# Two-layer modulated network with S5 and SSD mixers and Strassen-style MLPs

A Trainium2 kernel in Tile, and a series of changes to it. Each change is traced through the code, then its result is given.

The kernel runs two layers, an S5 mixer with a gated unit and an SSD mixer, each followed by an MLP and each stage behind a modulated RMS norm. Most weights are loaded into `raw` tiles, split by the scalar and vector engines into a high and a low part, and multiplied in three matmuls per term (`mm3`) that accumulate in a PSUM bank. The MLPs work on 2 × 2 blocks with seven products: the up half treats sixteen row pairs and stores its blocks in `bscr`, and the down half walks seven products of eight steps. Generators such as `s5_uproj` and `s5_main` interleave independent work in code order. Dependencies between tile accesses order the engines and the DMA queues, and each tag of a pool has a fixed number of slots that a tile takes at its first write.

## The inputs

The reference program's inputs, by name, type and shape:

~~~text
x: float32 [1, 1024, 1024]
c: float32 [1, 1024]
ada_w: float32 [2, 1024, 6144]
ada_b: float32 [2, 6144]
norm_mix_g: float32 [2, 1024]
norm_mlp_g: float32 [2, 1024]
mlp_w1: float32 [2, 1024, 4096]
mlp_w2: float32 [2, 4096, 1024]
s5_w_in: float32 [1, 1024, 1024]
s5_lambda_re: float32 [1, 64, 64]
s5_lambda_im: float32 [1, 64, 64]
s5_log_dt: float32 [1, 64]
s5_b_re: float32 [1, 64, 64, 16]
s5_b_im: float32 [1, 64, 64, 16]
s5_c_re: float32 [1, 64, 16, 64]
s5_c_im: float32 [1, 64, 16, 64]
s5_d: float32 [1, 1024]
s5_w_glu: float32 [1, 1024, 2048]
s5_b_glu: float32 [1, 2048]
m2_w_in: float32 [1, 1024, 5152]
m2_conv_w: float32 [1, 4, 3072]
m2_conv_b: float32 [1, 3072]
m2_dt_bias: float32 [1, 32]
m2_a_log: float32 [1, 32]
m2_d: float32 [1, 32]
m2_norm_g: float32 [1, 2048]
m2_w_out: float32 [1, 2048, 1024]
final_norm_g: float32 [1024]
~~~

## The kernel

This version passes the check below. Parts that the changes do not touch are left out, as marked.

~~~python
import math
import struct
from contextlib import ExitStack
from types import SimpleNamespace
import concourse.bass as bass
import concourse.tile as tile
from concourse import mybir
from concourse.masks import make_identity
from concourse._compat import with_exitstack
F32 = mybir.dt.float32
F32R = mybir.dt.float32r
I32 = mybir.dt.int32
AF = mybir.ActivationFunctionType
ALU = mybir.AluOpType
PSUM = bass.MemoryType.PSUM
DRAM = bass.MemoryType.DRAM
P = 128
D = 1024
L = 1024
HT = 512
KT = D // P
EARLY = 5
DOWN = "b11", "t3", "t2", "b22", "t1", "t4", "b21"
UPS = 14
EPS = 1e-5
MAGIC = 12582912.0
TWO_PI = 6.283185
C_ADAB = 0
C_GMIX = 96
C_GMLP = 112
C_GFIN = 128
C_BGLU = 136
C_CONVW = 152
C_CONVB = 248
C_D = 272
C_NG = 288
C_N = 304
def bits(v):
    return struct.unpack("I", struct.pack("f", v))[0]
def unbits(v):
    return struct.unpack("f", struct.pack("I", v))[0]
def half_of(half):
    return slice(half * HT, half * HT + HT)
def blk(i, n=P):
    return slice(i * n, i * n + n)
def psum(K):
    K.turn += 1
    i = K.turn % (6 if K.wide else 4)
    if i >= 4:
        return K.pw.tile([P, 512], F32, tag="pw", name="pd")
    return (K.ps if i < 2 or not K.psb else K.psb).tile([P, 512], F32, tag="ps", name="pd")
def psw(K):
    return K.pw.tile([P, 512], F32, tag="pw", name="pm")
def tmp(K, name):
    return K.tmp.tile([P, 512], F32, tag="t", bufs=6, name=name)
def split(K, hi, lo, src):
    K.nc.scalar.copy(hi, src)
    K.nc.vector.tensor_tensor(lo, src, hi.bitcast(F32), op=ALU.subtract)
def unit(K, src, n=1024):
    return unit_of(K, unit_raw(K, src, n), n)
def unit_raw(K, src, n=1024):
    raw = K.raw.tile([P, 1024], F32, tag="raw", name="raw")[:, 0:n]
    K.nc.sync.dma_start(raw, src)
    return raw
def unit_of(K, raw, n=1024):
    K.wturn = (K.wturn + 1) % len(K.wring)
    wt = K.wring[K.wturn]
    hi = wt.tile([P, 1024], F32R, tag="whi", name="whi")[:, 0:n]
    lo = wt.tile([P, 1024], F32R, tag="wlo", name="wlo")[:, 0:n]
    split(K, hi, lo, raw)
    return hi, lo
def unit_ring(K, *pools):
    K.wring, K.wturn = list(pools), -1
def mm3(K, ps, terms, start=True, stop=True, more=False):
    n = len(terms)
    for i, (wh, wl, xh, xl) in enumerate(terms):
        K.nc.tensor.matmul(ps, wh, xh, start=start and i == 0, stop=False, skip_group_check=more)
        K.nc.tensor.matmul(ps, wh, xl, start=False, stop=False, skip_group_check=more)
        K.nc.tensor.matmul(ps, wl, xh, start=False, stop=stop and i == n - 1, skip_group_check=more)
def project(K, u, h, half, p=None, ks=range(KT)):
    p = p or psum(K)
    wh, wl = u
    terms = [(wh[:, blk(k)], wl[:, blk(k)], *h[k][half]) for k in ks]
    mm3(K, p, terms, ks[0] == 0, ks[-1] == KT - 1)
    return p
def rsqrt(K, y, v):
    V = K.nc.vector
    n = v.shape[1]
    i = K.tmp.tile([P, n], I32, tag="rsi", name="rsi")
    t = K.tmp.tile([P, n], F32, tag="rst", name="rst")
    V.tensor_scalar(i, v.bitcast(I32), 1, None, op0=ALU.logical_shift_right)
    V.tensor_scalar(i, i, -1, 0x5F3759DF, op0=ALU.mult, op1=ALU.add)
    yy = i.bitcast(F32)
    for _ in range(3):
        V.scalar_tensor_tensor(t, yy, -0.5, yy, op0=ALU.mult, op1=ALU.mult)
        V.tensor_tensor(t, t, v, op=ALU.mult)
        V.scalar_tensor_tensor(y, t, 1.5, yy, op0=ALU.add, op1=ALU.mult)
        yy = y
def pss(K):
    return K.pss.tile([P, 512], F32, tag="pss", name="pn")
def spread(K, y, bank=pss):
    pb = bank(K)
    for j in range(4):
        K.nc.tensor.matmul(pb[:, blk(j)], y[:, j:j + 1].to_broadcast([P, P]), K.ident, start=True, stop=True)
    return pb
def rstd_half(K, xs, bank=pss, between=lambda: None):
    nc = K.nc
    ss = tmp(K, "ss")
    for k, xa in enumerate(xs):
        if k == 0:
            nc.scalar.activation(ss, xa, AF.Square)
        else:
            sq = tmp(K, "sq")
            nc.scalar.activation(sq, xa, AF.Square)
            nc.vector.tensor_tensor(ss, ss, sq, op=ALU.add)
    pt = pss(K)
    for j in range(4):
        nc.tensor.matmul(pt[:, j:j + 1], ss[:, blk(j)], K.ones, start=True, stop=True)
    v = K.tmp.tile([P, 4], F32, tag="rsv", name="rsv")
    nc.vector.tensor_scalar(v, pt[:, 0:4], 1.0 / D, EPS, op0=ALU.mult, op1=ALU.add)
    y = K.tmp.tile([P, 4], F32, tag="rsy", name="rsy")
    rsqrt(K, y, v)
    between()
    return spread(K, y, bank)
def rstd_first(K, x, load):
    nc = K.nc
    pr = [psw(K), psw(K)]
    for k in range(KT):
        load(k)
        for f in range(2):
            sq = tmp(K, "sq")
            nc.scalar.activation(sq, x[k][f], AF.Square)
            nc.tensor.matmul(pr[f][0:1], K.ones, sq, start=k == 0, stop=k == KT - 1)
    pt = columns(K, pr, 8)
    v = K.tmp.tile([P, 8], F32, tag="rfv", name="rfv")
    nc.vector.tensor_scalar(v, pt[:, 0:8], 1.0 / D, EPS, op0=ALU.mult, op1=ALU.add)
    y = K.tmp.tile([P, 8], F32, tag="rfy", name="rfy")
    rsqrt(K, y, v)
    return [spread(K, y[:, f * 4:f * 4 + 4], psw) for f in range(2)]
def norm_steps(K, x, half, each, bank, order):
    nc = K.nc
    ss = K.br.tile([P, HT], F32, tag="ss", name="ss", bufs=1)
    for n, k in enumerate(order):
        if n == 0:
            nc.scalar.activation(ss, x[k][half], AF.Square)
        else:
            sq = tmp(K, "sq")
            nc.scalar.activation(sq, x[k][half], AF.Square)
# ... lines 149 to 154 left out
    v = K.tmp.tile([P, 4], F32, tag="rsv", name="rsv")
    nc.vector.tensor_scalar(v, pt[:, 0:4], 1.0 / D, EPS, op0=ALU.mult, op1=ALU.add)
    y = K.tmp.tile([P, 4], F32, tag="rsy", name="rsy")
# ... lines 158 to 162 left out
    for k in order:
        each(k, pb)
        yield
def norm_tile(K, x, h, pb, G, sh):
    t = tmp(K, "nt")
    K.nc.vector.scalar_tensor_tensor(t, x, G, pb, op0=ALU.mult, op1=ALU.mult)
    shift_split(K, t, h, sh)
def shift_split(K, t, h, sh):
    hi, lo = h
    K.nc.scalar.activation(hi, t, AF.Identity, bias=sh)
    K.nc.vector.scalar_tensor_tensor(lo, t, sh, hi.bitcast(F32), op0=ALU.add, op1=ALU.subtract)
def h_tile(K, k, half, s, dtype=F32R):
    nm = f"h{k}{half}{'hl'[s]}"
    return K.hp.tile([P, HT], dtype, tag=nm, name=nm)
def h_half(K, h, half):
    for k in range(KT):
        h[k][half] = (h_tile(K, k, half, 0), h_tile(K, k, half, 1))
def h_new():
    return [[None, None] for _ in range(KT)]
def x_tiles(pool, order=range(KT)):
    x = h_new()
    for k in order:
        for f in range(2):
            x[k][f] = pool.tile([P, HT], F32, tag=f"x{k}{f}", name=f"x{k}{f}")
    return x
def x_load(K, x, src, ks=range(KT)):
    for k in ks:
        for f in range(2):
            K.nc.sync.dma_start(x[k][f], src[k, :, half_of(f)])
def together(main, other, ratio):
    for _ in main:
        for _ in range(ratio):
            next(other, None)
def drain(gen):
    for _ in gen:
        pass
def mod_rows(K, pool, c):
    nc = K.nc
    t = K.raw.tile([P, 1024], F32, tag="raw", name="craw")
    nc.sync.dma_start(t, c.to_broadcast([P, D]))
    K.cond = pool.tile([P, D], F32, name="cond")
    nc.scalar.activation(K.cond, t, AF.Tanh, scale=0.5)
    nc.vector.scalar_tensor_tensor(K.cond, K.cond, 1.0, t, op0=ALU.add, op1=ALU.mult)
def mod_setup(K):
    nc = K.nc
    cc, tc = K.tmp.tile([P, 8], F32, tag="cc", name="cc"), K.tmp.tile([P, 8], F32, tag="ct", name="ct")
    nc.sync.dma_start(cc, K.io.ccol)
    nc.scalar.activation(tc, cc, AF.Tanh, scale=0.5)
    K.condc = K.const.tile([P, 8], F32, name="condc")
    nc.vector.scalar_tensor_tensor(K.condc, tc, 1.0, cc, op0=ALU.add, op1=ALU.mult)
    K.mod = K.const.tile([P, 96], F32, name="mod")
    K.G = K.const.tile([P, 32], F32, name="G")
def mod_block(K, ada, i, j):
    nc = K.nc
    o = i * 48 + j * 8
    acc = K.tmp.tile([P, 8], F32, tag="macc", name="macc")
    for k in range(8):
        mod_dot(K, ada[i, j * 8 + k], acc[:, k:k + 1])
        if k < 7:
            yield
    m = K.mod[:, o:o + 8]
    nc.vector.scalar_tensor_tensor(
        m, acc, 0.5, K.cst[:, C_ADAB + o:C_ADAB + o + 8], op0=ALU.mult, op1=ALU.add
    )
    if j in (1, 4):
        s = i * 2 + (j == 4)
        g0 = (C_GMLP if j == 4 else C_GMIX) + i * 8
        nc.vector.scalar_tensor_tensor(
            K.G[:, s * 8:s * 8 + 8], m, 1.0, K.cst[:, g0:g0 + 8], op0=ALU.add, op1=ALU.mult
        )
    yield
def mod_dot(K, w, acc):
    pool, bufs = (K.adap, K.nada) if K.adap else (K.raw, 4)
    r = pool.tile([P, 1024], F32, tag="ada" if K.adap else "raw", name="ada", bufs=bufs)
    K.nc.sync.dma_start(r, w)
    K.nc.vector.scalar_tensor_tensor(r, r, 1.0, K.cond, op0=ALU.mult, op1=ALU.mult, accum_out=acc)
def columns(K, rows, n):
    nc = K.nc
    row = K.wt.tile([P, 1024], F32, tag="whi", name="row")
    for f, r in enumerate(rows):
        nc.scalar.copy(row[0:1, half_of(f)], r[0:1])
    pt = pss(K)
    for j in range(n):
        nc.tensor.matmul(pt[:, j:j + 1], row[0:1, blk(j)], K.ones[0:1], start=True, stop=True)
    return pt
def mod_shift(K, w):
    nc = K.nc
    rows = [psum(K), psum(K)]
    for k in range(KT):
        r = K.adap.tile([P, 1024], F32, tag="ada", name="ada", bufs=K.nada)
        nc.sync.dma_start(r, w[k])
        for f in range(2):
            nc.tensor.matmul(
                rows[f][0:1], K.condc[:, k:k + 1], r[:, half_of(f)], start=k == 0, stop=k == KT - 1
            )
        yield
    pt = columns(K, rows, 8)
    nc.vector.scalar_tensor_tensor(
        K.mod[:, 0:8], pt[:, 0:8], 0.5, K.cst[:, C_ADAB:C_ADAB + 8], op0=ALU.mult, op1=ALU.add
    )
def mod_gate(K, ada, k):
    V = K.nc.vector
    acc = K.tmp.tile([P, 1], F32, tag="mac1", name="mac1")
    mod_dot(K, ada[0, 16 + k], acc)
    m = K.mod[:, 16 + k:17 + k]
    V.scalar_tensor_tensor(m, acc, 0.5, K.cst[:, C_ADAB + 16 + k:C_ADAB + 17 + k], op0=ALU.mult, op1=ALU.add)
    V.tensor_scalar(K.g1h[:, k:k + 1], m, 0.5, None, op0=ALU.mult)
def mods(K, ada, i, js):
    for j in js:
        yield from mod_block(K, ada, i, j)
def modv(K, i, j):
    return K.mod[:, i * 48 + j * 8:i * 48 + j * 8 + 8]
def up_save(K, x, half, save):
    for k in range(KT):
        K.nc.gpsimd.dma_start(save[k, :, half_of(half)], x[k][half])
def up_first(K, x, G, sh, save):
    nc, V = K.nc, K.nc.vector
# ... lines 280 to 289 left out
def up_second(K, pan, pool, x, G, sh, save):
    nc, V = K.nc, K.nc.vector
    def panel(nm):
        return [
            tuple(pool.tile([P, HT], F32R, tag=f"{nm}{j}{s}", name=f"{nm}{j}{s}") for s in "hl") for j in range(4)
        ]
# ... lines 296 to 299 left out
    dsh = K.tmp.tile([P, 4], F32, tag="dsh", name="dsh")
# ... lines 301 to 329 left out
    yield
def of_pair(m):
    i = m // 2 * 4 + m % 2
    return i, i + 2
class Up:
    def __init__(self, K, w1, bscr, sscr, cscr):
        self.K, self.w1, self.bscr, self.sscr, self.cscr = K, w1, bscr, sscr, cscr
    def bank(self, m):
        K = self.K
        return (K.ps if m % 4 < 2 else K.psb).tile([P, 512], F32, tag="ps", name="px")
    def second_bank(self):
        return self.K.pw.tile([P, 512], F32, tag="pw", name="pv")
    def product(self, p, u, o, panel, start):
        w = [a[:, o:o + HT] for a in u]
        mm3(self.K, p, [(w[0][:, blk(j)], w[1][:, blk(j)], *panel[j]) for j in range(4)], start, more=True)
    def held(self, p, name, to=None):
        t = tmp(self.K, name)
        if to is None:
            self.K.nc.scalar.copy(t, p)
        else:
            self.K.nc.vector.tensor_tensor(t, to, p, op=ALU.add)
        return t
    def act(self, t, p=None, on_act=False):
        nc = self.K.nc
        if p is not None:
            nc.vector.tensor_tensor(t, t, p, op=ALU.add)
        if on_act:
            nc.scalar.activation(t, t, AF.Relu)
            nc.scalar.activation(t, t, AF.Square)
        else:
            nc.vector.scalar_tensor_tensor(t, t, 0.0, t, op0=ALU.max, op1=ALU.mult)
        return t
    def put(self, nm, m, t):
        self.K.nc.gpsimd.dma_start(self.bscr[DOWN.index(nm)][m // 2][m % 2], t)
    def minus(self, nm, m, a, b, to=None):
        t = to if to is not None else self.K.to.tile([P, HT], F32, tag="tt", name="tt", bufs=4)
        self.K.nc.vector.tensor_tensor(t, a, b, op=ALU.subtract)
        self.put(nm, m, t)
        return t
    def early(self, m, pan):
        nc = self.K.nc
        u0 = unit(self.K, self.w1[of_pair(m)[0]])
        X, Z = self.bank(m), self.second_bank()
        self.product(X, u0, 0, pan.b11, True)
        s1 = self.held(X, "s1")
        nc.gpsimd.dma_start(self.sscr[m], s1)
        self.product(Z, u0, HT, pan.b21, True)
        nc.gpsimd.dma_start(self.cscr[m], self.act(self.held(Z, "s1z", s1), None, True))
    def rows(self, m, pool, late):
        K, V, g = self.K, self.K.nc.vector, SimpleNamespace()
        r0, r1 = [unit_raw(K, self.w1[i]) for i in of_pair(m)]
        g.u0 = unit_of(K, r0) if late else None
        a22 = pool.tile([P, 1024], F32R, tag="br", name="a22", bufs=2)
        g.a22 = a22[:, 0:HT], a22[:, HT:]
        split(K, *g.a22, r1[:, HT:])
        V.tensor_tensor(r1[:, HT:], r1[:, 0:HT], r1[:, HT:], op=ALU.add)
        V.tensor_tensor(r1[:, 0:HT], r0[:, 0:HT], r1[:, 0:HT], op=ALU.subtract)
        V.tensor_tensor(r0[:, 0:HT], r1[:, HT:], r0[:, 0:HT], op=ALU.subtract)
        V.tensor_tensor(r0[:, HT:], r0[:, HT:], r0[:, 0:HT], op=ALU.subtract)
        g.u1 = unit_of(K, r0)
        g.u2 = unit_of(K, r1)
        return g
    def pair(self, m, g, pan, ahead):
        K = self.K
        X = self.bank(m)
        if g.u0:
            s = None
            self.product(X, g.u0, 0, pan.b11, True)
            b12 = self.held(X, "s1")
            Z = self.second_bank()
            self.product(Z, g.u0, HT, pan.b21, True)
        else:
            s, b12 = tmp(K, "s"), tmp(K, "b12")
            K.nc.sync.dma_start(s, self.sscr[m])
            K.nc.sync.dma_start(b12, self.cscr[m])
        self.product(X, g.u1, 0, pan.t2, not g.u0)
        s2 = self.held(X, "s2", s)
        W = self.second_bank()
        self.product(W, g.u2, 0, pan.t3, True)
        s7 = self.held(W, "s7", s)
        if g.u0:
            self.act(b12, Z)
        ahead()
        self.product(X, g.u2, HT, pan.t1, False)
        b21 = self.act(s7, X, not g.u0)
        self.put("b21", m, b21)
        self.product(W, g.a22, 0, pan.t4, False)
        b22 = self.act(s2, W, not g.u0)
        self.put("b22", m, b22)
        self.minus("t3", m, b22, b12)
        self.product(X, g.u1, HT, pan.b22, False)
        if s is None:
            b11 = tmp(K, "r")
            K.nc.scalar.activation(b11, X, AF.Relu)
            self.act(b11)
        else:
            b11 = self.act(s, X, True)
        self.put("b11", m, b11)
        t1 = self.minus("t1", m, b12, b11, b12)
        t2 = self.minus("t2", m, b22, t1)
        self.minus("t4", m, b21, t2)
def mlp_down(K, pool, x, bscr, w2, gate, xscr, mid, extra):
    nc, V = K.nc, K.nc.vector
    held = [h_tile(K, p % 8, 0, p // 8, F32) for p in range(16)]
    A11, A12, A21, A22 = range(4)
    def block(s, a, i):
        return w2[s, i, :, a * 256:a * 256 + 256].rearrange("i p c -> p i c")
    def raw_w(q, s, after):
        if q == 0:
            for j in range(2):
                if after is not None:
                    nc.scalar.copy(held[2 * s + j][:, 0:1], after)
                d = held[2 * s + j].rearrange("p (i c) -> p i c", i=2)
                nc.sync.dma_start(d, block(s, A11, slice(2 * j, 2 * j + 2)))
            return None
        raws = []
        for a in ((A21,), (A22,), (A12,), (A21, A22), (A22,), (A12,))[q - 1]:
            t = K.raw.tile([P, 1024], F32, tag="raw", name="raw")
            nc.sync.dma_start(t.rearrange("p (i c) -> p i c", i=4), block(s, a, slice(0, 4)))
            raws.append(t)
        return raws
    def raw_b(q, s):
        if q == 0:
            t = K.raw.tile([P, 1024], F32, tag="raw", name="br")
        else:
            t = (K.wz, pool)[s // 2 % 2].tile([P, 1024], F32, tag="br", name="br", bufs=2)
        t = t.rearrange("p (a t) -> p a t", a=2)
        nc.sync.dma_start(t, bscr[q][s].rearrange("a p t -> p a t"))
        return t
    def split_w(q, s, raw):
        wt = K.wring[(K.wturn + 1) % len(K.wring)]
        hd = held[2 * s:2 * s + 2]
        if q == 4:
            V.tensor_tensor(raw[0], raw[0], raw[1], op=ALU.add)
        if q > 2:
            return unit_of(K, raw[0])
        K.wturn = (K.wturn + 1) % len(K.wring)
        hi = wt.tile([P, 1024], F32R, tag="whi", name="whi")
        lo = wt.tile([P, 1024], F32R, tag="wlo", name="wlo")
# ... lines 469 to 475 left out
        return hi, lo
    def split_w3(s, raw):
        for j in range(2):
            c = half_of(j)
            V.tensor_tensor(raw[:, c], raw[:, c], held[2 * s + j], op=ALU.subtract)
    def split_b(s, t):
        b = []
        for j in range(2):
            k = (2 * s + j) % 8
            b.append((h_tile(K, k, 1, 0), h_tile(K, k, 1, 1)))
            split(K, *b[j], t[:, j])
        return b
    steps = [(q, s) for q in range(7) for s in range(8)]
    raws, ready = {}, {}
    def load(n, after=None):
        if n < len(steps):
            raws[n] = raw_w(*steps[n], after), raw_b(*steps[n])
    def prepare(n):
        if n < len(steps):
            q, s = steps[n]
            w, b = raws.pop(n)
            if q == 3:
                split_w3(s, w[0])
            ready[n] = split_w(q, s, w), split_b(s, b)
    def evacuate(q, i, p):
        def add(m, f):
            V.scalar_tensor_tensor(x[m][f], p, gate[:, m:m + 1], x[m][f], op0=ALU.mult, op1=ALU.add)
        a, b = 2 * i, 2 * i + 1
        for m, f in (
            ((a, 1),), ((b, 0), (b, 1)), ((b, 1),), ((a, 0),), ((b, 0), (a, 0)), ((b, 1),), ((a, 1),)
        )[q]:
            add(m, f)
    def banks(q):
        if q in (0, 6):
            return [(K.ps if i < 2 else K.psb).tile([P, HT], F32, tag="ps", name="py") for i in range(4)]
        if q in (1, 3, 5):
            return [psw(K) if i < 3 else pss(K) for i in range(4)]
# ... lines 513 to 517 left out
    X = None
    back = [(k, 1) for k in range(0, KT, 2)] + [(k, f) for k in range(1, KT, 2) for f in range(2)]
    back += [(k, 0) for k in range(0, KT, 2)]
    for n, (q, s) in enumerate(steps):
# ... lines 522 to 531 left out
        if s == 0:
            X = X if q == 4 or q == 2 else banks(q)
            if q == 0:
                first = X
            if q in (2, 4):
                X = first
# ... lines 538 to 547 left out
        if q == 4 and s == 7:
            norms = mid(0, lambda K: K.ps.tile([P, 512], F32, tag="ps", name="pn"), range(KT))
# ... lines 550 to 571 left out
    drain(norms)
def accumulate(K, us, a, f, m, x, gate, to=None):
    p = psum(K)
    wh, wl = us[m // 2]
    o = (m % 2) * 4
    mm3(K, p, [(wh[:, blk(o + k)], wl[:, blk(o + k)], *a[f, k]) for k in range(4)])
    o = (to or x)[m][f]
    K.nc.vector.scalar_tensor_tensor(o, p, gate[:, m:m + 1], x[m][f], op0=ALU.mult, op1=ALU.add)
def exp_acc(K, pool, x, n, minus_one=False):
    V = K.nc.vector
    def T(nm, dt=F32):
        return pool.tile([P, n], dt, tag=f"ea_{nm}{n}", bufs=1, name=f"ea_{nm}")
    xc, k, r, p, ki = T("xc"), T("k"), T("r"), T("p"), T("ki", I32)
    e = T(f"e{int(minus_one)}")
    V.tensor_scalar(xc, x, -87.0, 88.0, op0=ALU.max, op1=ALU.min)
    V.tensor_scalar(k, xc, 1.4426950408889634, MAGIC, op0=ALU.mult, op1=ALU.add)
    V.tensor_scalar(k, k, MAGIC, None, op0=ALU.subtract)
    V.scalar_tensor_tensor(r, k, -0.693359375, xc, op0=ALU.mult, op1=ALU.add)
    V.scalar_tensor_tensor(r, k, 2.12194440e-4, r, op0=ALU.mult, op1=ALU.add)
    fact = [1.0 / math.factorial(i) for i in range(9)]
    V.tensor_scalar(p, r, fact[8], fact[7], op0=ALU.mult, op1=ALU.add)
    for i in range(6, 0, -1):
        V.tensor_tensor(p, p, r, op=ALU.mult)
        V.tensor_scalar(p, p, fact[i], None, op0=ALU.add)
    V.tensor_tensor(p, p, r, op=ALU.mult)
    V.tensor_scalar(k, k, 127.0, None, op0=ALU.add)
    V.tensor_copy(ki, k)
    V.tensor_scalar(ki, ki, 23, None, op0=ALU.logical_shift_left)
    s = ki.bitcast(F32)
    V.tensor_tensor(p, p, s, op=ALU.mult)
    V.tensor_tensor(e, p, s, op=ALU.add)
    if not minus_one:
        return e
    m1 = T("m1")
    V.scalar_tensor_tensor(m1, s, -1.0, p, op0=ALU.add, op1=ALU.add)
    return e, m1
def sines(K, out, t, turn, bias, u):
    V = K.nc.vector
    V.tensor_scalar(u, t, turn, MAGIC, op0=ALU.add, op1=ALU.add)
    V.scalar_tensor_tensor(u, u, MAGIC, t, op0=ALU.subtract, op1=ALU.subtract)
    K.nc.scalar.activation(out, u, AF.Sin, bias=bias, scale=-TWO_PI)
def s5_tables(K, keep, pool, Lm):
    nc, V, S = K.nc, K.nc.vector, SimpleNamespace()
    def T(nm, n=64):
        return pool.tile([P, n], F32, name=nm, tag=nm, bufs=1)
    def KT_(nm, n=64):
        return keep.tile([P, n], F32, name=nm, tag=nm, bufs=1)
# ... lines 619 to 646 left out
    mag = pool.tile([P, 64, 9], F32, name="mag", tag="mag", bufs=1)
# ... lines 648 to 653 left out
    it = pool.tile([P, 132], I32, name="iti", tag="iti", bufs=1)
# ... lines 655 to 657 left out
    ph = pool.tile([P, 64, 9], F32, name="ph", tag="ph", bufs=1)
# ... lines 659 to 665 left out
    for nm in "12":
        r = keep.tile([P, 64, 9], F32, name="R" + nm, tag="R" + nm, bufs=1)
        u = pool.tile([P, 64, 9], F32, name="su", tag="su", bufs=1)
# ... lines 669 to 698 left out
def s5_front(K, S, pool, outp, m):
    nc, V, io = K.nc, K.nc.vector, K.io
    def TT(o, a, b, op):
        V.tensor_tensor(o, a, b, op=op)
    def T(shape, tag, bufs=1):
        return pool.tile(shape, F32, name=tag, tag=tag, bufs=bufs)
    BC = T([P, 4, 8, 16], "BC", 2)
# ... lines 706 to 716 left out
    def cplx(out, X, Y1, Y2, qs):
        sh = [P, 4, 16, 8]
        t = T(sh, "ct")
        out = out[:, qs]
        TT(out, X[:, 0, qs].unsqueeze(3).to_broadcast(sh), Y1[:, qs].unsqueeze(2).to_broadcast(sh), ALU.mult)
        TT(t, X[:, 1, qs].unsqueeze(3).to_broadcast(sh), Y2[:, qs].unsqueeze(2).to_broadcast(sh), ALU.mult)
        TT(out, out, t, ALU.add)
    R1, R2 = [r[:, gs, :] for r in S.R]
    G = SimpleNamespace()
    G.ET = outp.tile([P, 8, 16, 8], F32, name="ET", tag="ET", bufs=2)
    G.Fa = outp.tile([P, 8, 16, 8], F32, name="Fa", tag="Fa", bufs=3)
# ... lines 728 to 737 left out
    kp = K.raw.tile([P, 1024], F32, tag="raw", name="kp")[0:16].rearrange("p (t g h) -> p t g h", t=8, g=8)
# ... lines 739 to 757 left out
def s5_back(K, S, G, pool, outp, m):
    nc, V = K.nc, K.nc.vector
    def T(shape, tag, bufs=1):
        return pool.tile(shape, F32, name=tag, tag=tag, bufs=bufs)
    def O(shape, tag, bufs=2):
        return outp.tile(shape, F32, name=tag, tag=tag, bufs=bufs)
    M = T([P, 1024], "M")
    nc.gpsimd.dma_start(M, K.kscr[m % 2][:, :, 0:1024].rearrange("h s x -> (h s) x"))
    G.M = O([P, 8, 16, 8], "Mp")
    nc.scalar.copy(G.M, M.rearrange("p (t g h) -> p g h t", t=8, g=8))
    G.Fb = O([P, 8, 16, 8], "Fb")
    nc.gpsimd.dma_start(G.Fb[0:64], G.Fa[64:128])
    nc.gpsimd.dma_start(G.Fb[64:128], G.Fa[0:64])
    G.E = O([P, 8, 192], "E")
    for qd in range(2):
        qs = blk(qd, 4)
        pe = pss(K)
        for g in range(4):
            nc.tensor.transpose(pe[:, blk(g)], G.ET[:, qd * 4 + g].rearrange("p h s -> p (h s)"), K.ident)
        pe3 = pe.rearrange("p (g s) -> p g s", g=4)
        nc.scalar.copy(G.E[:, qs, 0:128], pe3)
        nc.scalar.copy(G.E[:, qs, 128:192], pe3[:, :, 0:64])
    t, u = T([P, 8, 128], "tph"), T([P, 8, 128], "su")
    for g in range(8):
        nc.scalar.activation(t[:, g, :], S.iota[:, 0:128], AF.Identity, scale=S.phi[:, m * 8 + g:m * 8 + g + 1])
    V.tensor_scalar(u, t, MAGIC, None, op0=ALU.add)
    V.scalar_tensor_tensor(u, u, MAGIC, t, op0=ALU.subtract, op1=ALU.subtract)
    nc.scalar.activation(t, u, AF.Abs)
    G.co, G.si = [], []
    for qd in range(2):
        qs = blk(qd, 4)
        co, si = O([P, 4, 128], "co", 3), O([P, 4, 128], "si", 3)
        nc.scalar.activation(si, u[:, qs], AF.Sin, scale=S.nsgn)
        nc.scalar.activation(co, t[:, qs], AF.Sin, scale=-TWO_PI, bias=S.quarter)
        G.co.append(co)
        G.si.append(si)
def s5_uproj(K, h, w):
    nc = K.nc
    ahead = unit(K, w[0])
    for m in range(KT):
        u = ahead
        if m < KT - 1:
            ahead = unit(K, w[m + 1])
        us = K.raw.tile([P, 1024], F32, tag="raw", name="us").rearrange("p (s c) -> p s c", s=8)
        for f in range(2):
            p = project(K, u, h, f)
            nc.scalar.copy(us[:, :, blk(f, 64)], p.rearrange("p (c s) -> p s c", s=8))
            if f == 0:
                yield
        nc.scalar.dma_start(K.uscr[m], us)
        yield
def s5_main(K, S, G, outp, m):
    nc, V = K.nc, K.nc.vector
    def TT(o, a, b, op):
        V.tensor_tensor(o, a, b, op=op)
    def quad(t):
        return t.rearrange("p (g c) -> p g c", g=4)
    U = outp.tile([P, 8, 128], F32, tag="U", name="U", bufs=2)
    nc.sync.dma_start(U, K.uscr[m].rearrange("(g h) s c -> (h s) g c", h=16))
    for qd in range(2):
        g0 = m * 8 + qd * 4
        qs = blk(qd, 4)
        p1, p2 = psw(K), psw(K)
        for g in range(4):
            gg = qd * 4 + g
            nc.tensor.matmul(p1[:, blk(g)], G.E[:, gg, 0:128], U[:, gg, :], start=True, stop=True)
            nc.tensor.matmul(p2[:, blk(g)], G.E[:, gg, 64:192], U[:, gg, :], start=True, stop=True)
        qa, qb = quad(tmp(K, "qa")), quad(tmp(K, "qb"))
        TT(qa, quad(p1), G.co[qd], ALU.mult)
        TT(qb, quad(p2), G.si[qd], ALU.mult)
        TT(qa, qa, qb, ALU.add)
        for g in range(4):
            V.tensor_tensor_scan(
                qb[:, g, :], S.rho[:, g0 + g:g0 + g + 1].to_broadcast([P, 128]), qa[:, g, :], 0.0,
                op0=ALU.mult, op1=ALU.add,
            )
        r1, r2 = qa, qb
        TT(r1, qb, G.co[qd], ALU.mult)
        TT(r2, qb, G.si[qd], ALU.mult)
        py = psw(K)
        for g in range(4):
            gg = qd * 4 + g
            o = py[:, blk(g)]
            later = py[:, g * P + 1:g * P + P]
            nc.tensor.matmul(o, G.M[:, gg].rearrange("p h t -> p (h t)"), U[:, gg, :], start=True, stop=False)
            for F, r in ((G.Fa, r1), (G.Fb, r2)):
                nc.tensor.matmul(
                    later, F[:, gg].rearrange("p h t -> p (h t)"), r[:, g, 0:127], start=False, stop=F is G.Fb
                )
        gy = tmp(K, "gy")
        nc.scalar.activation(gy, py, AF.Gelu_apprx_tanh)
        nc.scalar.dma_start(K.gscr[m, qs].rearrange("g h t c -> (h t) g c"), quad(gy))
        yield
def s5_gather(K, g, m):
    nc, V = K.nc, K.nc.vector
    t = K.raw.tile([P, 1024], F32, tag="raw", name="gfm").rearrange("p (t c) -> p t c", t=8)
# ... lines 854 to 860 left out
def glu_units(K, w, m):
    return [unit(K, w[i]) for i in (m, 8 + m)]
def glu(K, x, src, g, w, us, begun, ada, mid):
    nc, V = K.nc, K.nc.vector
    bg = K.cst[:, C_BGLU:C_BGLU + 16]
# ... lines 866 to 887 left out
def ssd_setup(K, keep, pool, h):
    nc, V, S, io = K.nc, K.nc.vector, SimpleNamespace(), K.io
    def TT(o, a, b, op):
        V.tensor_tensor(o, a, b, op=op)
    def T(nm, sh=(P, 256), dt=F32):
        return pool.tile(list(sh), dt, name=nm, tag=nm, bufs=1)
    def KP(nm, sh=(P, 256)):
        return keep.tile(list(sh), F32, name=nm, tag=nm, bufs=1)
# ... lines 896 to 908 left out
    for f in range(2):
        p = psum(K)
        mm3(K, p[0:32], [(wh[:, blk(k, 32)], wl[:, blk(k, 32)], *h[k][f]) for k in range(KT)])
        nc.scalar.activation(dtf[:, half_of(f)], p[0:32], AF.Identity, bias=db)
        if f == 0:
            yield
    pt = psum(K)
    for c in range(8):
        nc.tensor.transpose(pt[:, blk(c, 32)], dtf[:, blk(c)], K.ident[0:32, 0:32])
    v, na = T("v"), T("na")
    V.tensor_copy(v, pt[:, 0:256])
    V.tensor_scalar(na, v, -1.0, None, op0=ALU.mult)
    TT(na, na, v, ALU.min)
    e = exp_acc(K, pool, na, 256)
    z, z2, p = T("z"), T("z2"), T("pp")
    V.tensor_scalar(z, e, 2.0, None, op0=ALU.add)
    V.reciprocal(z, z)
    TT(z, z, e, ALU.mult)
    TT(z2, z, z, ALU.mult)
    V.tensor_scalar(p, z2, 2.0 / 17, 2.0 / 15, op0=ALU.mult, op1=ALU.add)
    for n in (13, 11, 9, 7, 5, 3, 1):
        TT(p, p, z2, ALU.mult)
        V.tensor_scalar(p, p, 2.0 / n, None, op0=ALU.add)
    TT(p, p, z, ALU.mult)
    S.dt = KP("dt")
    V.scalar_tensor_tensor(S.dt, v, 0.0, p, op0=ALU.max, op1=ALU.add)
    ea = exp_acc(K, pool, al, 32)
# ... lines 936 to 942 left out
    yield S
    pc, pr = psum(K), psum(K)
    nc.tensor.matmul(pc[:, 0:256], S.tri, adt, start=True, stop=True)
    nc.tensor.matmul(pc[:, 256:512], ones, adt, start=True, stop=True)
    for i in range(2):
        nc.tensor.matmul(pr[:, blk(i)], adt[:, blk(i)], S.tri, start=True, stop=True)
    S.cs, S.ncs, S.cdec, S.ddt = KP("cs"), KP("ncs"), KP("cdec"), KP("ddt")
    V.tensor_copy(S.cs, pc[:, 0:256])
# ... lines 951 to 960 left out
def ssd_proj(K, pool, h, g):
    nc, V, io = K.nc, K.nc.vector, K.io
    def start(i):
        cr = pool.tile([P, 3 + L], F32, tag="cr", name="cr", bufs=2)
        acc = pool.tile([P, L], F32, tag="cacc", name="cacc", bufs=2)
        V.memset(cr[:, 0:3], 0.0)
        return i, unit(K, io.w_xbc[i]), cr, acc
    def half(t, f):
        i, u, cr, acc = t
        p = project(K, u, h, f)
        nc.scalar.copy(cr[:, 3 + f * HT:3 + f * HT + HT], p)
        nc.scalar.activation(acc[:, half_of(f)], p, AF.Identity, scale=K.cw[:, i, 3:4], bias=K.cb[:, i:i + 1])
# ... lines 973 to 1005 left out
def ssd_group(K, S, pool, g):
    nc, V = K.nc, K.nc.vector
    dcol = K.cst[:, C_D:C_D + 16]
    def TT(o, a, b, op):
        V.tensor_tensor(o, a, b, op=op)
    def T(nm, sh, bufs=1):
        return pool.tile(sh, F32, name=nm, tag=nm, bufs=bufs)
# ... lines 1013 to 1091 left out
def ssd_out(K, x, src, gate, x1, mid):
    nc, V = K.nc, K.nc.vector
    ng = K.cst[:, C_NG:C_NG + 16]
    def begin(g):
        if g == 3:
            K.wturn = -1
        us = [unit(K, K.io.w_out[g * 4 + i]) for i in range(4)]
        v = K.tmp.tile([P, 8], F32, tag="ov", name="ov")
        y = K.tmp.tile([P, 8], F32, tag="oy", name="oy")
        V.tensor_scalar(v, K.ssq[:, blk(g, 8)], 1.0 / 512, 4 * EPS, op0=ALU.mult, op1=ALU.add)
        rsqrt(K, y, v)
        return g, us, y, {}
    def rows(t, f):
        g, _, y, _ = t
        pb = spread(K, y[:, f * 4:f * 4 + 4])
        for j in range(4):
            yr = tmp(K, "yr")
            nc.sync.dma_start(yr, K.yscr[g * 4 + j, :, half_of(f)])
            V.scalar_tensor_tensor(yr, yr, ng[:, g * 4 + j:g * 4 + j + 1], pb, op0=ALU.mult, op1=ALU.mult)
            yield j, yr
    def half(t, f, it=None):
        for j, yr in it or rows(t, f):
            t[3][f, j] = (h_tile(K, j, f, 0), h_tile(K, j, f, 1))
            split(K, *t[3][f, j], yr)
# ... lines 1116 to 1139 left out
def trunk(ctx: ExitStack, tc: tile.TileContext, io, out):
    nc = tc.nc
    K = SimpleNamespace(nc=nc, tc=tc, io=io, turn=-1, psb=None, wide=False, adap=None, nada=2, nact=7)
    def perm(name, **kw):
        return ctx.enter_context(tc.tile_pool(name=name, **kw))
# ... lines 1145 to 1152 left out
    def scr(name, shape):
        return dr.tile(shape, F32, name=name)
# ... lines 1155 to 1161 left out
    K.rscr = scr("rscr", [8, P, L])
    K.bscr = [[[scr(f"b{i}{q}{s}", [2, P, HT]) for s in range(8)] for q in range(7)] for i in range(2)]
    K.cscr = scr("cscr", [UPS, P, HT])
    K.sscr = scr("sscr", [UPS, P, HT])
    K.hscr = [scr(f"hscr{i}", [8, P, L]) for i in range(2)]
    def right(name, n=1):
        return tc.alloc_tile_pool(name=name, bufs=n, side="right", reuse_waits="tile")
    def banks(name, n):
        return tc.alloc_tile_pool(name=name, bufs=n, space=PSUM, reuse_waits="tile")
    def left(name, n=1):
        return tc.alloc_tile_pool(name=name, bufs=n, reuse_waits="tile")
    def mlp(i, x, xa, up, pan, gate, mid, cond=None, mods=(), gates=()):
        mods, gates = iter(mods), iter(gates)
        K.wz = right("wz" + str(i), 2)
        unit_ring(K, K.wt, K.wt, K.wy, K.wz, K.wz)
        for t in ("whi", "wlo"):
            K.wz.tile([P, 1024], F32R, tag=t, name=t, bufs=2)
        rows = up.rows(0, K.wz, False)
        K.to = right("to" + str(i))
        for m in range(16):
            ahead = []
            up.pair(m, rows, pan, lambda: m < 15 and ahead.append(up.rows(m + 1, K.wz, m + 1 >= UPS)))
            rows = ahead and ahead[0]
            if m >= 4:
                next(gates, None)
        K.to.release()
        K.tp.release()
        xl = left("xl" + str(i))
        x = x_tiles(xl)
        K.br = right("br" + str(i))
        K.adap = K.br if cond else None
        mlp_down(
            K, K.br, x, K.bscr[i], io.w2[i], gate, K.hscr[i], lambda *a: mid(x, *a), lambda: next(mods, None)
        )
        drain(mods)
        K.adap = None
        K.br.release()
        K.wz.release()
        xl.release()
    K.cst = K.const.tile([P, C_N], F32, name="cst")
    nc.sync.dma_start(K.cst, io.cst)
    mod_setup(K)
    K.ident = K.const.tile([P, P], F32, name="ident")
    make_identity(nc, K.ident)
    K.ones = K.const.tile([P, 1], F32, name="ones")
    nc.vector.memset(K.ones, 1.0)
    K.g1h = K.const.tile([P, 8], F32, name="g1h")
    K.bgh = K.const.tile([P, 8], F32, name="bgh")
    nc.vector.tensor_scalar(K.bgh, K.cst[:, C_BGLU + 8:C_BGLU + 16], 0.5, None, op0=ALU.mult)
    conv = K.const.tile([P, 120], F32, name="conv")
    nc.vector.tensor_scalar(conv, K.cst[:, C_CONVW:C_CONVW + 120], 0.5, None, op0=ALU.mult)
    K.cw = conv[:, 0:96].rearrange("p (i t) -> p i t", t=4)
    K.cb = conv[:, 96:120]
    K.ssq = K.const.tile([P, 32], F32, name="ssq")
    K.wide = False
    K.ps, K.pss = banks("ps", 2), banks("pss5", 3)
    keep5 = tc.alloc_tile_pool(name="keep5", bufs=1, reuse_waits="tile")
    xp = right("x0")
    mod_rows(K, xp, io.c)
    x0 = [xp.tile([P, 1024], F32, tag=f"x0{k}", name=f"x0{k}") for k in range(KT)]
    x = [[t[:, half_of(f)] for f in range(2)] for t in x0]
    t5 = right("tab5")
    Lm = t5.tile([P, 3, 64], F32, name="lam", tag="lam", bufs=1)
    nc.sync.dma_start(Lm, io.lam.rearrange("a p g -> p a g"))
    K.adap, K.nada = right("md"), 8
    pb = rstd_first(K, x, lambda k: nc.sync.dma_start(x0[k], io.x[k]))
    shift, scale = mod_shift(K, io.ada0), mod_block(K, io.ada, 0, 1)
    for k in range(KT):
        next(scale)
        if k >= 4:
            next(shift)
    drain(shift)
    h = h_new()
    for f in range(2):
        h_half(K, h, f)
        for k in range(KT):
            nc.vector.scalar_tensor_tensor(x[k][f], x[k][f], K.G[:, k:k + 1], pb[f], op0=ALU.mult, op1=ALU.mult)
        for k in range(KT):
            shift_split(K, x[k][f], h[k][f], K.mod[:, k:k + 1])
    K.adap.release()
    K.adap, K.nada = None, 2
    S = s5_tables(K, keep5, t5, Lm)
    t5.release()
    xp.release()
    gen5 = right("gen5")
    main5 = right("main5")
    g = h_new()
    up = s5_uproj(K, h, io.s5_w_in)
    G = {}
    def front(m):
        if m < 8:
            G[m] = s5_front(K, S, gen5, main5, m)
    def back(m):
        if m < 8:
            s5_back(K, S, G[m], gen5, main5, m)
    next(up)
    next(up)
    z = tmp(K, "kz")[:, 0:448]
    nc.vector.memset(z, 0.0)
    for ks in K.kscr:
        before = ks[:, :, 0:896].rearrange("h s (r x) -> (h s) r x", r=2)
        nc.sync.dma_start(before, z.unsqueeze(1).to_broadcast([P, 2, 448]))
    front(0)
    back(0)
    next(up)
    next(up)
    front(1)
    for m in range(8):
        mn = s5_main(K, S, G[m], main5, m)
        next(mn)
        next(up, None)
        drain(mn)
        back(m + 1)
        front(m + 2)
        next(up, None)
        if m == 6:
            us = glu_units(K, io.s5_w_glu, 0)
    K.pss.release()
    K.psb, K.pss = banks("psb", 2), banks("pss", 1)
    for k in range(EARLY):
        s5_gather(K, g, k)
    begun = [[project(K, u, g, f, ks=range(EARLY)) for u in us] for f in range(2)]
    for p in (main5, gen5, keep5):
        p.release()
# ... lines 1286 to 1320 left out
    h1 = h_new()
    def mid(x, f, bank, order):
        G, sh = K.G[:, 16:24], modv(K, 1, 0)
        def each(k, pb):
            h1[k][f] = (h_tile(K, k, f, 0), h_tile(K, k, f, 1))
            norm_tile(K, x[k][f], h1[k][f], pb, G[:, k:k + 1], sh[:, k:k + 1])
            nc.gpsimd.dma_start(K.rscr[k, :, half_of(f)], x[k][f])
        return norm_steps(K, x, f, each, bank, order)
# ... lines 1329 to 1343 left out
    S = next(setup)
# ... lines 1345 to 1348 left out
    sp = right("ssd")
    def upto(pr, n):
        for left in pr:
            if left <= n:
                return
# ... lines 1354 to 1388 left out
    xa.release()
    def final(x, f, bank, order):
        def each(k, pb):
            t = tmp(K, "ot")
            gf = K.cst[:, C_GFIN + k:C_GFIN + k + 1]
            nc.vector.scalar_tensor_tensor(t, x[k][f], gf, pb, op0=ALU.mult, op1=ALU.mult)
            nc.sync.dma_start(out[k, :, half_of(f)], t)
        return norm_steps(K, x, f, each, bank, order)
# ... lines 1397 to 1399 left out
def layout(i):
    import numpy as np
    def units(w):
        m = w.shape[1] // P
        return w.reshape(KT, P, m, P).transpose(2, 1, 0, 3).reshape(m, P, 1024)
    def pairs(w):
        n = w.shape[0] // 512
        return w.reshape(n, 4, P, 4, 2, P).transpose(0, 3, 2, 4, 1, 5).reshape(n, 4, P, 1024)
    def cols(v):
        return v.reshape(-1, P).T
    def both(a):
        return np.concatenate([a, a], axis=0)
    def states(re, im):
        o = np.stack([both(re.transpose(1, 0, 2)), both(im.transpose(1, 0, 2))], 1)
        return o.reshape(P, 2, 8, 8, 16).transpose(2, 0, 1, 3, 4)
# ... lines 1415 to 1449 left out
def kernel(**inputs):
# ... lines 1451 to 1456 left out
    for name, a in arrays.items():
        setattr(io, name, nc.dram_tensor(f"in_{name}", a.shape, mybir.dt.from_np(a.dtype), kind="ExternalInput").ap())
    out = nc.dram_tensor("out", (KT, P, L), F32, kind="ExternalOutput").ap()
# ... lines 1460 to 1464 left out
~~~

## The check

Each version is built for the chip and then run in the instruction-level simulator with its race detector on. The run must end, and the outputs must be finite and agree with the reference within bounds. A version can fail by a data race (a PSUM bank conflict among them), a semaphore race, a deadlock, NaN or inf, wrong values, a read of memory that it has not written, or a refusal by the build. The simulator fills memory that was never written with NaN and refuses most reads of bytes that still belong to an earlier tile. Tile gives a tile its slot at its first write; tiles of one tag take their slots in the order in which the code first writes them, while other ready work may be reordered; a deadlock over slots is found when the kernel is built.

## Change 1, to the kernel above

~~~diff
--- before.py
+++ after.py
@@ -375,9 +375,9 @@
         nc.gpsimd.dma_start(self.sscr[m], s1)
         self.product(Z, u0, HT, pan.b21, True)
         nc.gpsimd.dma_start(self.cscr[m], self.act(self.held(Z, "s1z", s1), None, True))
-    def rows(self, m, pool, late):
-        K, V, g = self.K, self.K.nc.vector, SimpleNamespace()
-        r0, r1 = [unit_raw(K, self.w1[i]) for i in of_pair(m)]
+    def sums(self, m, pool, late):
+        K, V, g = self.K, self.K.nc.vector, SimpleNamespace(m=m)
+        r0, r1 = g.raws = [unit_raw(K, self.w1[i]) for i in of_pair(m)]
         g.u0 = unit_of(K, r0) if late else None
         a22 = pool.tile([P, 1024], F32R, tag="br", name="a22", bufs=2)
         g.a22 = a22[:, 0:HT], a22[:, HT:]
@@ -386,48 +386,54 @@
         V.tensor_tensor(r1[:, 0:HT], r0[:, 0:HT], r1[:, 0:HT], op=ALU.subtract)
         V.tensor_tensor(r0[:, 0:HT], r1[:, HT:], r0[:, 0:HT], op=ALU.subtract)
         V.tensor_tensor(r0[:, HT:], r0[:, HT:], r0[:, 0:HT], op=ALU.subtract)
-        g.u1 = unit_of(K, r0)
-        g.u2 = unit_of(K, r1)
         return g
-    def pair(self, m, g, pan, ahead):
-        K = self.K
-        X = self.bank(m)
+    def units(self, g):
+        g.u1 = unit_of(self.K, g.raws[0])
+        g.u2 = unit_of(self.K, g.raws[1])
+    def begin(self, g, pan):
+        K, m = self.K, g.m
+        g.X = self.bank(m)
         if g.u0:
-            s = None
-            self.product(X, g.u0, 0, pan.b11, True)
-            b12 = self.held(X, "s1")
-            Z = self.second_bank()
+            g.s, Z = None, self.second_bank()
+            self.product(g.X, g.u0, 0, pan.b11, True)
+            g.b12 = self.held(g.X, "s1")
             self.product(Z, g.u0, HT, pan.b21, True)
         else:
-            s, b12 = tmp(K, "s"), tmp(K, "b12")
-            K.nc.sync.dma_start(s, self.sscr[m])
-            K.nc.sync.dma_start(b12, self.cscr[m])
-        self.product(X, g.u1, 0, pan.t2, not g.u0)
-        s2 = self.held(X, "s2", s)
-        W = self.second_bank()
-        self.product(W, g.u2, 0, pan.t3, True)
-        s7 = self.held(W, "s7", s)
+            g.s = tmp(K, "s")
+            K.nc.sync.dma_start(g.s, self.sscr[m])
+        self.product(g.X, g.u1, 0, pan.t2, not g.u0)
+        g.s2 = self.held(g.X, "s2", g.s)
+        g.W = self.second_bank()
+        self.product(g.W, g.u2, 0, pan.t3, True)
+        g.s7 = self.held(g.W, "s7", g.s)
         if g.u0:
-            self.act(b12, Z)
-        ahead()
-        self.product(X, g.u2, HT, pan.t1, False)
-        b21 = self.act(s7, X, not g.u0)
-        self.put("b21", m, b21)
-        self.product(W, g.a22, 0, pan.t4, False)
-        b22 = self.act(s2, W, not g.u0)
-        self.put("b22", m, b22)
-        self.minus("t3", m, b22, b12)
-        self.product(X, g.u1, HT, pan.b22, False)
-        if s is None:
-            b11 = tmp(K, "r")
-            K.nc.scalar.activation(b11, X, AF.Relu)
+            self.act(g.b12, Z)
+    def middle(self, g, pan):
+        K, m = self.K, g.m
+        if not g.u0:
+            g.b12 = self.K.to.tile([P, HT], F32, tag="b12", name="b12", bufs=2)
+            K.nc.sync.dma_start(g.b12, self.cscr[m])
+        self.product(g.X, g.u2, HT, pan.t1, False)
+        g.b21 = self.act(g.s7, g.X, not g.u0)
+        self.put("b21", m, g.b21)
+        self.product(g.W, g.a22, 0, pan.t4, False)
+        g.b22 = self.act(g.s2, g.W, not g.u0)
+        self.put("b22", m, g.b22)
+        self.minus("t3", m, g.b22, g.b12)
+    def last(self, g, pan):
+        self.product(g.X, g.u1, HT, pan.b22, False)
+    def finish(self, g):
+        K, m = self.K, g.m
+        if g.s is None:
+            b11 = K.to.tile([P, HT], F32, tag="b12", name="r", bufs=2)
+            K.nc.scalar.activation(b11, g.X, AF.Relu)
             self.act(b11)
         else:
-            b11 = self.act(s, X, True)
+            b11 = self.act(g.s, g.X, True)
         self.put("b11", m, b11)
-        t1 = self.minus("t1", m, b12, b11, b12)
-        t2 = self.minus("t2", m, b22, t1)
-        self.minus("t4", m, b21, t2)
+        t1 = self.minus("t1", m, g.b12, b11, g.b12)
+        t2 = self.minus("t2", m, g.b22, t1)
+        self.minus("t4", m, g.b21, t2)
 def mlp_down(K, pool, x, bscr, w2, gate, xscr, mid, extra):
     nc, V = K.nc, K.nc.vector
     held = [h_tile(K, p % 8, 0, p // 8, F32) for p in range(16)]
@@ -1176,14 +1182,24 @@
         unit_ring(K, K.wt, K.wt, K.wy, K.wz, K.wz)
         for t in ("whi", "wlo"):
             K.wz.tile([P, 1024], F32R, tag=t, name=t, bufs=2)
-        rows = up.rows(0, K.wz, False)
+        now, done = up.sums(0, K.wz, False), None
+        up.units(now)
         K.to = right("to" + str(i))
-        for m in range(16):
-            ahead = []
-            up.pair(m, rows, pan, lambda: m < 15 and ahead.append(up.rows(m + 1, K.wz, m + 1 >= UPS)))
-            rows = ahead and ahead[0]
+        for m in range(17):
+            ahead = up.sums(m + 1, K.wz, m + 1 >= UPS) if m < 15 else None
+            if now:
+                up.begin(now, pan)
+            if done:
+                up.last(done, pan)
+            if ahead:
+                up.units(ahead)
+            if done:
+                up.finish(done)
+            if now:
+                up.middle(now, pan)
             if m >= 4:
                 next(gates, None)
+            now, done = ahead, now
         K.to.release()
         K.tp.release()
         xl = left("xl" + str(i))
~~~

The change splits `rows` and `pair` into `sums`, `units`, `begin`, `middle`, `last` and `finish`, and overlaps each pair's end with the next pair's start. Two things are to be checked: whether six slots of tag `t` cover `s`, `s2` and `s7` of two open pairs, and whether the late `g.u0`, coded before `last(done)`, gets its ring slot only after `last` has read the older `g.u1`.

A pair below 14 writes three tiles of tag `t`: `s`, `s2` and `s7`; its `b12` comes from `K.to`. A late pair writes `b12` through `self.held(g.X, "s1")`, then `s2` and `s7`, and draws `r` from `K.to`. In trip m, `begin` opens pair m while pair m-1 still waits for `finish`; pair m-2 had its `finish` one trip earlier. Two open pairs hold 3 + 3 of six slots, and `finish` asks for no seventh.

`unit_ring` lists five turns. Pair m below 14 takes units 2m and 2m+1, pair 14 takes 28 to 30, and the `g.u0` of pair 15 is unit 31, on turn 1 with unit 26. Unit 26 is the `g.u1` of pair 13, which `last` reads in trip 14, coded after the split of unit 31. A slot is freed only after all its tile's readers, so that split waits. `last` needs `g.X`, unit 26 and `pan.b22`, none made from unit 31, and ready work may pass the waiting split. The wait ends.

Verdict: it passes the check.

Result: the version passed the check.

## Change 2, on top of change 1

~~~diff
--- before.py
+++ after.py
@@ -799,15 +799,32 @@
         G.si.append(si)
 def s5_uproj(K, h, w):
     nc = K.nc
-    ahead = unit(K, w[0])
-    for m in range(KT):
+    def put(us, f, p):
+        nc.scalar.copy(us[:, :, blk(f, 64)], p.rearrange("p (c s) -> p s c", s=8))
+    def new():
+        return K.raw.tile([P, 1024], F32, tag="raw", name="us").rearrange("p (s c) -> p s c", s=8)
+    u = [unit(K, w[0]), unit(K, w[1])]
+    p = [psum(K), psum(K)]
+    for k in range(KT):
+        for i in range(2):
+            project(K, u[i], h, 0, p[i], [k])
+    both = [new(), new()]
+    for i in range(2):
+        put(both[i], 0, p[i])
+    yield
+    for i in range(2):
+        put(both[i], 1, project(K, u[i], h, 1))
+        nc.scalar.dma_start(K.uscr[i], both[i])
+        if i == 0:
+            ahead = unit(K, w[2])
+        yield
+    for m in range(2, KT):
         u = ahead
         if m < KT - 1:
             ahead = unit(K, w[m + 1])
-        us = K.raw.tile([P, 1024], F32, tag="raw", name="us").rearrange("p (s c) -> p s c", s=8)
+        us = new()
         for f in range(2):
-            p = project(K, u, h, f)
-            nc.scalar.copy(us[:, :, blk(f, 64)], p.rearrange("p (c s) -> p s c", s=8))
+            put(us, f, project(K, u, h, f))
             if f == 0:
                 yield
         nc.scalar.dma_start(K.uscr[m], us)
~~~

The change makes `s5_uproj` project its first two units together on half 0, then each on half 1, with one yield fewer. Two things are to be checked: whether `uscr[m]` is still written before `s5_main` loads it for every `m`, and whether `u[1]` keeps its `whi` and `wlo` slots until its half 1 projection, which follows the split of `ahead`.

The store of `uscr[0]` stands before the second yield, that of `uscr[1]` before the third. For m from 2 to 7 each trip yields twice, so its store comes with call 2m+1. `trunk` calls `next(up)` four times before its main loop and twice in each trip, so 4 + 2m calls precede the `next(mn)` that loads `K.uscr[m]`. That exceeds 2m+1 by three, and call 2 serves m = 0. Every store is coded before its load, and the dependency through `K.uscr` orders them.

`w[2]` is split after `project(K, u[i], h, 1)` with i = 0, the last reader of `u[0]`. A slot is freed after all readers of its tile, so `w[2]` can take the slots of `w[0]` but not those of `u[1]`. The ring holds at least two units. `w[3]` is split after the last read of `u[1]`. The interleaved groups in `p` lie in two banks, and by the Trainium skill's page "PSUM — Partial Sum Buffer" a `start` clears only its own bank's bits.

Verdict: it passes the check.

Result: the version passed the check.

## Change 3, on top of change 1

~~~diff
--- before.py
+++ after.py
@@ -1272,6 +1272,7 @@
             s5_back(K, S, G[m], gen5, main5, m)
     next(up)
     next(up)
+    next(up)
     z = tmp(K, "kz")[:, 0:448]
     nc.vector.memset(z, 0.0)
     for ks in K.kscr:
@@ -1279,8 +1280,6 @@
         nc.sync.dma_start(before, z.unsqueeze(1).to_broadcast([P, 2, 448]))
     front(0)
     back(0)
-    next(up)
-    next(up)
     front(1)
     for m in range(8):
         mn = s5_main(K, S, G[m], main5, m)
~~~

The change advances `up` three times before `front(0)` and `back(0)` and drops the two advances after them, so the main loop starts one step earlier in `s5_uproj`. Two things are to be checked: whether each `uscr[m]` is written before `s5_main` loads it, and whether the half-filled `us`, held across `front(0)` and `front(1)`, leaves enough `raw` slots for `kp` and the weight loads.

In `s5_uproj` the store to `K.uscr[m]` is reached by call 2m+2. Three calls precede the main loop, and each trip makes two, both after its `next(mn)`, so 3 + 2m calls precede the load of `K.uscr[m]`. That is one more than 2m+2 for every m from 0 to 7. From call 17 on the generator has ended, and `next(up, None)` has a default. Each store is coded before its load, and the dependency through `K.uscr` orders the two.

The third call loads the raw tile of `w[2]` and half fills the `us` of unit 1. `mod_dot` gives tag `raw` 4 slots. Until the fourth call the demand is one for `us`, one for `w[2]` until its split, and one `kp` each for `front(0)` and `front(1)`: four, even with none of these released, and the readers of the earlier `raw` tiles are all coded by the second call. `w[3]` is loaded in the fifth call, after `nc.scalar.dma_start(K.uscr[m], us)` in the fourth. That fourth call projects the already split `w[1]` and takes no `raw` slot, so `us` gives its slot back.

Verdict: it passes the check.

Result: the version passed the check.
